# A change to a kernel

A Trainium2 kernel in raw Bass. Each change is traced through the code before it is run; then its result is given, and at the end why.

## The inputs

From the reference program:

~~~python
D_MODEL = 1024
BATCH = 1
SEQ = 512
DEPTH = 2
DEC_BATCH = 8
DEC_SEQ = 8
PAST_LEN = 1024
PAGE_SIZE = 128
N_A = DEPTH // 2
N_B = DEPTH - N_A
A_HEADS = 8
A_DK = 128
A_DV = 128
A_QK = A_HEADS * A_DK
A_VD = A_HEADS * A_DV
QKV_W = 2 * A_QK + A_VD
A_IN = QKV_W + A_VD + 2 * A_HEADS
A_CONV = 4
A_CHUNK = 64
B_HEADS = 8
B_DH = 64
B_VD = 2 * B_DH
B_QD = 2 * B_HEADS * B_DH
B_KVD = B_QD + B_HEADS * B_VD
ROPE_THETA = 10000.0
Q_BLOCK = 128
D_FF = 2816
F_CONV = 3
EPS = 1e-6
kernel_name = 'yoco_gdn_diffattn_convffn_step'
_drawn_inputs = setup_inputs
def setup_inputs(seed: int = 0) -> dict:
    key = jax.random.key(seed)
    ks = iter(jax.random.split(key, 40))
    f32 = jnp.float32
    def nrm(shape, scale):
        return jax.random.normal(next(ks), shape, f32) * scale
    def gain(shape):
        return 1.0 + nrm(shape, 0.02)
    n_pages = PAST_LEN // PAGE_SIZE
    n_used = DEC_BATCH * n_pages
    n_pool = n_used + max(n_used // 4, 1)
    page_table = jax.random.permutation(next(ks), n_pool)[:n_used].reshape(
        DEC_BATCH, n_pages).astype(jnp.int32)
    A = jax.random.uniform(next(ks), (N_A, A_HEADS), f32, 1.0, 16.0)
    dt = jnp.exp(jax.random.uniform(next(ks), (N_A, A_HEADS), f32, math.log(1e-3), math.log(1e-1)))
    return {
        'x_prompt': nrm((BATCH, SEQ, D_MODEL), 1.0),
        'x_sample': nrm((DEC_BATCH, DEC_SEQ, D_MODEL), 1.0),
        'state_delta': nrm((N_A, DEC_BATCH, A_HEADS, A_DK, A_DV), 0.1),
        'state_dconv': nrm((N_A, DEC_BATCH, A_CONV - 1, QKV_W), 1.0),
        'state_fconv': nrm((DEPTH, DEC_BATCH, F_CONV - 1, D_FF), 1.0),
        'cache_k': nrm((n_pool, PAGE_SIZE, 2 * B_HEADS, B_DH), 1.0),
        'cache_v': nrm((n_pool, PAGE_SIZE, B_HEADS, B_VD), 1.0),
        'page_table': page_table,
        'a_norm': gain((N_A, D_MODEL)),
        'a_w_in': nrm((N_A, D_MODEL, A_IN), D_MODEL ** -0.5),
        'a_conv_w': nrm((N_A, A_CONV, QKV_W), A_CONV ** -0.5),
        'a_A_log': jnp.log(A),
        'a_dt_bias': dt + jnp.log(-jnp.expm1(-dt)),
        'a_o_gain': gain((N_A, A_DV)),
        'a_w_out': nrm((N_A, A_VD, D_MODEL), A_VD ** -0.5),
        'kv_norm': gain((D_MODEL,)),
        'w_kv': nrm((D_MODEL, B_KVD), D_MODEL ** -0.5),
        'b_norm': gain((N_B, D_MODEL)),
        'b_w_q': nrm((N_B, D_MODEL, B_QD), D_MODEL ** -0.5),
        'b_lambda': nrm((N_B, 4, B_DH), 0.1),
        'b_subln': gain((N_B, B_VD)),
        'b_w_out': nrm((N_B, B_HEADS * B_VD, D_MODEL), (B_HEADS * B_VD) ** -0.5),
        'f_norm': gain((DEPTH, D_MODEL)),
        'f_w_up': nrm((DEPTH, D_MODEL, 2 * D_FF), D_MODEL ** -0.5),
        'f_conv_w': nrm((DEPTH, F_CONV, D_FF), F_CONV ** -0.5),
        'f_w_down': nrm((DEPTH, D_FF, D_MODEL), D_FF ** -0.5),
        'final_norm': gain((D_MODEL,)),
    }
def setup_inputs(seed=0):
    import zlib
    import numpy as np
    out = dict(_drawn_inputs(seed))
    spreads = {}
    factors = {'a_o_gain': 3.75, 'kv_norm': 2.85, 'b_norm': 5.566, 'b_subln': 6.295, 'final_norm': 2.79}
    for name, (base, spread) in spreads.items():
        noise = np.random.default_rng([zlib.crc32(name.encode()), seed]).standard_normal(out[name].shape)
        drawn = base * np.exp(spread * noise) if base else spread * noise
        out[name] = __import__('jax').numpy.asarray(drawn.astype(out[name].dtype))
    for name, factor in factors.items():
        out[name] = (out[name] * factor).astype(out[name].dtype)
    return out
~~~

## The kernel

This version passes the check below. Parts that the changes do not touch are left out, as marked.

~~~python
from contextlib import ExitStack
import concourse.bass as bass
from concourse import mybir
F32 = mybir.dt.float32
FR = mybir.dt.float32r
I32 = mybir.dt.int32
ALU = mybir.AluOpType
ACT = mybir.ActivationFunctionType
AX = mybir.AxisListType
P = 128
D = 1024
KB = D // P
SEQ = 512
NS = 8
TS = 8
ST = NS * TS
T = SEQ + ST
HALF = T // 2
TD = T + ST
NT = SEQ // P
H = 8
QKV = 3 * H * P
NQ = QKV // P
# ... lines 24 to 34 left out
SF = CF - 1 + TS
LA = SEQ + CA - 1 + NS * SA
LF = SEQ + CF - 1 + NS * SF
RA = NS * (CA - 1) + CA
# ... lines 39 to 45 stand in the diff
C_CAUSAL = 1424
C_NEW = 1552
C_COS = 2064
C_SIN = 2384
# ... lines 50 to 53 left out
O_ACC = O_HT + KB * T
O_SQ = O_ACC + T
O_RB = O_SQ + T
O_C = O_RB + T
# ... lines 58 to 60 left out
O_W = O_NT + 2 * KB * TD
O_R = O_W + 12288
END = 53144
def yoco_step(nc, io):
# ... lines 65 to 71 left out
    with ctx:
# ... lines 73 to 82 left out
        PS = ctx.enter_context(nc.psum_tensor("PS", [P, 8, 512], F32))
        def sem(name):
            return ctx.enter_context(nc.semaphore(name))
# ... lines 86 to 96 left out
        def at(off, *shape):
            n = size(shape)
            return shaped(place(off, n, F32), shape)
        def at_r(off, *shape):
            n = size(shape)
            return shaped(place(off, n, FR), shape)
        def as_f(off, *shape):
            n = size(shape)
            return shaped(place(off, n, FR).bitcast(F32), shape)
# ... lines 106 to 110 left out
        C = at(O_C, C_END)
        ident, ones = C[:, C_ID:C_ID + P], C[:, C_ONE:C_ONE + P]
        S = at(O_S, H, P)
        sm = [O_SM]
        def small(*shape):
            v = at(sm[0], *shape)
            n = 1
            for s in shape:
                n *= s
            sm[0] += n
            assert sm[0] <= O_S
            return v
        gT = small(KB, 6)
        hgT = small(2)
        eps = small(1)
        one = small(1)
        tick = small(1)
        bst, gst = [small(4) for _ in range(2)], [small(4) for _ in range(2)]
        alog, dtb = small(H), small(H)
        beta, gate = small(NT + 1, H), small(NT + 1, H)
        sp1, sp2, sp3 = small(NT + 1, H), small(NT + 1, H), small(NT + 1, H)
        betaS, gateS = small(4), small(4)
        rt = small(NT + 1)
        lamv = at(O_R + 14000, 4, 64)
        lamt = at(O_R + 14256, 2, 64)
        lams = small(2)
        lame = small(2)
        nlam = small(1)
        rowc = small(1)
# ... lines 140 to 147 stand in the diff
            def __init__(self, off, n, cols):
                w = KB * cols
                self.n = n
                self.raw = [at(off + i * w, KB, cols) for i in range(n)]
                self.raw2 = [at(off + i * w, w) for i in range(n)]
                self.hi = [at_r(off + (n + 2 * i) * w, KB, cols) for i in range(n)]
                self.lo = [at_r(off + (n + 2 * i + 1) * w, KB, cols) for i in range(n)]
                self.hi2 = [at_r(off + (n + 2 * i) * w, w) for i in range(n)]
                self.lo2 = [at_r(off + (n + 2 * i + 1) * w, w) for i in range(n)]
                self.hi_f = [as_f(off + (n + 2 * i) * w, w) for i in range(n)]
        inW = Slots(O_W, 2, P)
        oq = O_W + 6 * KB * P
        qkvT = at(oq, NQ, T)
        oz = oq + NQ * T
        zT = at(oz, H, T)
        o = oz + H * T
        X = at(oq, NT + 1, D)
        rowsG = at(oq + (NT + 1) * D, D)
        rowsH = at(oq + (NT + 2) * D, P)
        rowsI = at(oq + 6400, QKV)
        wab, wab_h, wab_l = at(oq + 9600, KB * 16), at_r(oq + 9728, KB * 16), at_r(oq + 9856, KB * 16)
        wab_hf = as_f(oq + 9728, KB * 16)
        wab_h3, wab_l3 = at_r(oq + 9728, KB, 16), at_r(oq + 9856, KB, 16)
# ... lines 171 to 175 left out
        gB = at(O_NT, 16, 512)
        gA = at(O_NT + 16 * 512, 16, 512)
        assert O_NT + 32 * 512 == oq
# ... lines 179 to 185 stand in the diff
        padF = [at(o + n * LF, LF) for n in range(2)]; o += 2 * LF
        cvF = [at(o + n * LF, LF) for n in range(2)]; o += 2 * LF
        cstF = at(o, NF, RF); o += NF * RF
# ... lines 189 to 195 left out
        QT = at(o, H, T); oh, oh_f = at_r(o, H, T), as_f(o, H, T); o += H * T
        OT = at(o, H, T); ol = at_r(o, H, T)
# ... lines 198 to 200 left out
        o += H * T
# ... lines 202 to 240 left out
        dve_ch, act_ch, pool_ch = sem("dve_ch"), sem("act_ch"), sem("pool_ch")
# ... lines 242 to 246 left out
        stgA = [sem("stgA0"), sem("stgA1")]
        stgP = [sem("stgP0"), sem("stgP1")]
        gpe = [sem("gpe0"), sem("gpe1")]
        gdv = [sem("gdv0"), sem("gdv1")]
# ... lines 251 to 257 stand in the diff
        s_out = sem("s_out")
        kv_mm, rope_read, rope_done, v_done, kt_tr, kt_ev = (sem(n) for n in (
            "kv_mm", "rope_read", "rope_done", "v_done", "kt_tr", "kt_ev"))
        lam_v, lam_e, lam_ok = sem("lam_v"), sem("lam_e"), sem("lam_ok")
        pq, psc, pmx, pex, pam, pat, pae, ppv, pov, pot, poe = (sem(n) for n in (
            "pq", "psc", "pmx", "pex", "pam", "pat", "pae", "ppv", "pov", "pot", "poe"))
# ... lines 264 to 270 left out
        def halves(bank):
            return PS[:, bank:bank + 2, 0:HALF]
        def two(v):
            return v.rearrange("p (a b) -> p a b", a=2)
        def bc(v, n):
            return v.unsqueeze(2).to_broadcast([v.shape[0], v.shape[1], n])
        def bu(v, n):
            return v.unsqueeze(1).to_broadcast([v.shape[0], n, v.shape[1]])
        def u4(v):
            return v.rearrange("p (u c) -> p u c", u=4)
        class Chain:
            def __init__(self, eng, s):
                self.eng, self.s, self.n, self.off = eng, s, 0, 0
            def link(self, ins):
                self.n += 1
                ins.then_inc(self.s, 1)
                self.eng.wait_ge(self.s, self.off + self.n)
            def enter(self, off):
                self.off, self.at = off, self.n
            def leave(self, per, count):
# ... lines 291 to 310 stand in the diff
                sp.dma_start(X[:, 0:NT, :], x_prompt[0].rearrange("(t p) d -> p t d", p=P)).then_inc(ld_x, 16)
                sp.dma_start(X[0:ST, NT, :], x_sample.rearrange("s t d -> (s t) d")).then_inc(ld_x, 16)
                for r, v in enumerate((a_norm[0:1], f_norm[0:1], kv_norm.unsqueeze(0), b_norm[0:1], f_norm[1:2],
# ... lines 314 to 327 left out
            def first_two(w, slots, sems):
                for n in range(2):
                    sp.dma_start(slots[n], w[:, :, n * P:(n + 1) * P]).then_inc(sems[n], 16)
            def stream(w, slots, sems, iters, done, base, started=False):
                if not started:
                    first_two(w, slots, sems)
                with sp.Fori(1, iters) as i:
                    for n in range(2):
                        sp.wait_ge(done, base + 2 * i + (n - 1))
                        sp.dma_start(slots[n], w[:, :, bass.ds(2 * P * i + n * P, P)]).then_inc(sems[n], 16)
# ... lines 338 to 341 left out
            sp.wait_ge(gdv[1], NT * len(R_DVE))
            sp.wait_ge(gac[1], NT * len(R_ACT))
            sp.wait_ge(gpl[1], NT * len(R_POOL))
# ... lines 345 to 352 left out
            for u in range(4):
                sp.wait_ge(s_upd, u + 1)
                for hh in range(2):
                    sp.dma_start(s_delta[0, :, 2 * u + hh].rearrange("s k v -> k s v"),
                                 SS[:, u, NS * hh:NS * (hh + 1), :]).then_inc(s_out, 16)
# ... lines 358 to 387 left out
            def out_kv(n):
                c = n % 2
                for t in range(NT + 1):
                    rows = P if t < NT else ST
                    m = 5 * c + t
                    if n < 2:
                        sp.wait_ge(rope_done, m + 1)
                        src, s = tok[m % 2][0:rows, :], out_k[m % 2]
                        kd, sd = p_k, s_k
                    else:
                        sp.wait_ge(v_done, m + 1)
                        src, s = (Vp[:, t, c * 512:(c + 1) * 512] if t < NT else Vn[0:ST, c * 512:(c + 1) * 512]), out_s
# ... lines 400 to 402 left out
                    sp.dma_start(dst, src).then_inc(s, 16)
# ... lines 404 to 453 left out
        def _(pe):
            def mm(out, lhsT, rhs, start=True, stop=True):
                return nc.tensor.matmul(out, lhsT, rhs, start=start, stop=stop)
            def tr(out, in_, n=P):
                return nc.tensor.transpose(out, in_, ident[0:n, 0:n])
# ... lines 459 to 462 left out
            tr(PS[:, 0, 48:50], rowsH[0:2, 0:P], 2).then_inc(ct_done, 1)
# ... lines 464 to 468 left out
            for m in range(KB):
# ... lines 470 to 474 left out
                tr(PS[:, b + 1, 0:ST], X[0:ST, NT, m * P:(m + 1) * P], ST).then_inc(xt_done, 1)
# ... lines 476 to 500 left out
            def channels(n2, w, wsem, wbase, src, kt, base):
# ... lines 502 to 523 left out
            for b in range(NQ):
                last = tr(PS[0:TA, b // 4, (b % 4) * P:(b % 4 + 1) * P], tailA[:, b, :])
            last.then_inc(tr_done, 1)
            pe.wait_ge(tr_evac, 1)
            def delta(groups, it, sample):
                cp = C_SAMPLE if sample else C_PROMPT
# ... lines 530 to 536 stand in the diff
                    for g in groups:
# ... lines 538 to 545 stand in the diff
                            return G[:, s, u * P:(u + 1) * P]
                        def bk(n, u):
                            return PS[:, b[n], u * P:(u + 1) * P]
                        gt = (gateS if sample else small_gate(g))
                        if r == 1:
                            for u in range(4):
                                mm(PS[:, b[0], u:u + 1], sl(SQK, u), ones[:, 0:1])
                                mm(PS[:, b[0], 4 + u:5 + u], sl(SQQ, u), ones[:, 0:1])
                            mm(PS[:, b[0], 8:12], U, gt)
                            mm(PS[:, b[0], 12:16], last_of, gt)
                            mm(PS[:, b[1], :], ones, G[:, GX, :])
                            for u in range(4):
                                tr(bk(2, u), sl(KS, u))
                            for u in range(4):
                                last = tr(bk(3, u), sl(VS, u))
# ... lines 561 to 621 left out
                        elif r == 14:
                            pe.wait_ge(ld_ss, 16 * 8)
                            for u in range(4):
                                for hs in range(16):
# ... lines 626 to 628 left out
                                    last = mm(out, SS[:, u, hs, :], G[:, QS:KHT + 1:KHT - QS, col:col + TS])
                            last.then_inc(s_prod, 1)
                            pe.wait_ge(s_prod_out, 1)
                            for u in range(4):
                                tr(bk(3, u), turned_prod[:, u, 0, :])
                                last = tr(bk(2, u), turned_prod[:, u, 1, :])
                        elif r == 15:
                            for u in range(4):
                                last = mm(bk(0, u), sl(TT, u), sl(ZZ, u))
                        elif r == 16:
                            for u in range(4):
                                last = mm(bk(1, u), sl(ATT, u), sl(VN, u))
                            if not sample:
                                for u in range(4):
# ... lines 643 to 649 stand in the diff
            pe.wait_ge(gates, 1)
            with pe.Fori(0, NT) as i:
                gtile = gate[:, bass.ds(i, 1), :].rearrange("p a h -> p (a h)")
                delta((0, 1), i, False)
            turned_prod = S.rearrange("p (u a) n -> p u a n", a=2)
            pe.wait_ge(s_gx, 1)
# ... lines 656 to 661 stand in the diff
                    pe.wait_ge(s_upd, u)
                for c in range(4):
# ... lines 664 to 671 stand in the diff
                pe.wait_ge(ld_rf, 32 * (l + 1))
                pe.wait_ge(cm_evac, B_WO[l] + 8 + 2)
                for j in range(NF):
                    last = tr(PS[:, 6, RF * j:RF * (j + 1)], rowsF[0:RF, j * P:(j + 1) * P], RF)
# ... lines 676 to 679 left out
                with pe.Fori(0, NF // 2) as i:
                    for j in range(2):
# ... lines 682 to 684 left out
                        for v in range(2):
                            pe.wait_ge(w_lo, 4 * i + (W_UP[l] + 2 * j + v + 1))
                            for h in range(2):
                                c = slice(h * HALF, (h + 1) * HALF)
# ... lines 689 to 738 left out
            with pe.Fori(0, H) as p:
                def scores(qt):
                    pe.wait_ge(pex, 4 * p + qt + 3)
# ... lines 742 to 744 left out
                    last.then_inc(psc, 1)
                def values(qt):
                    pe.wait_ge(pam, 4 * p + qt + 5)
                    pe.wait_ge(pae, 4 * p + qt + 3)
                    for kt in range(qt + 1):
                        last = tr(PS[:, 4 + qt % 2, kt * P:(kt + 1) * P], Am[qt % 2][:, kt * P:(kt + 1) * P])
                    last.then_inc(pat, 1)
                    pe.wait_ge(pae, 4 * p + qt + 5)
                    pe.wait_ge(poe, 4 * p + qt + 3)
# ... lines 754 to 756 left out
                    last.then_inc(ppv, 1)
                def turn(qt):
                    pe.wait_ge(pov, 4 * p + qt + 1)
                    tr(PS[:, 6 + qt % 2, P:2 * P], om[qt % 2]).then_inc(pot, 1)
# ... lines 761 to 773 left out
            pe.wait_ge(poe, 4 * H + 4)
# ... lines 775 to 853 left out
        def _(dve):
# ... lines 855 to 857 left out
            def copy(out, in_):
                return V.tensor_copy(out, in_)
            def tt(out, a, b, op):
                return V.tensor_tensor(out, a, b, op)
            V.memset(eps, EPS).then_inc(eps_set, 1)
# ... lines 863 to 871 left out
            def low(k, base, n):
                dve.wait_ge(xh_ready, base + k + 1)
                if n is None:
                    tt(xl[:, k, 0:T], hT[:, k, :], xh_f[:, k, 0:T], ALU.subtract).then_inc(xl_ready, 1)
# ... lines 876 to 878 left out
            def double(base):
                dve.wait_ge(xl_ready, base + 8)
                copy(xl[:, :, T:TD], xl_f[:, :, SEQ:T]).then_inc(dup, 1)
            for m in range(KB):
# ... lines 883 to 885 left out
                copy(hT[:, m, SEQ:T], PS[:, b + 1, 0:ST]).then_inc(h_ready, 1)
# ... lines 887 to 922 left out
            V.tensor_reduce(lams, lamt, AX.X, ALU.add).then_inc(lam_v, 1)
            dve.wait_ge(lam_e, 1)
            link(V.scalar_tensor_tensor(nlam, lame[:, 1:2], -LAM_INIT, lame[:, 0:1], ALU.add, ALU.subtract))
            V.scalar_tensor_tensor(rowc, C[:, C_MAP + 1:C_MAP + 2], nlam, C[:, C_MAP:C_MAP + 1], ALU.mult,
                                   ALU.add).then_inc(lam_ok, 1)
# ... lines 928 to 959 left out
            with dve.Fori(0, 4) as i:
                for n in range(2):
                    dve.wait_ge(cm_done, NQ + 2 * i + (n + 1))
                    tt(two(zT[:, bass.ds(2 * i + n, 1), :].rearrange("p a b -> p (a b)")), halves(2 * n),
                       two(rb), ALU.mult).then_inc(cm_evac, 1)
# ... lines 965 to 967 left out
            def delta(groups, it, sample):
                for r in range(1, ROUNDS + 1):
                    for g in groups:
                        if r not in R_DVE:
# ... lines 972 to 978 stand in the diff
                        def G4(s):
                            return u4(G[:, s, :])
                        def act(r_):
                            dve.wait_ge(gac[g], len(R_ACT) * it + upto(R_ACT, r_))
                        def pool(r_):
                            dve.wait_ge(gpl[g], len(R_POOL) * it + upto(R_POOL, r_))
                        dve.wait_ge(gpe[g], ROUNDS * it + r)
                        out = gdv[g]
                        if r == 1:
                            link(copy(gc[:, 0:4], b[0][:, 8:12]))
                            link(tt(gc[:, 4:8], b[0][:, 12:16], gc[:, 0:4], ALU.subtract))
                            copy(gc[:, 8:12], b[0][:, 12:16]).then_inc(stgD[g], 1)
                            for u in range(4):
                                ins = V.tensor_scalar(G[:, DD, u * P:(u + 1) * P], b[1][:, u * P:(u + 1) * P],
                                                      gc[:, u:u + 1], 0.0, ALU.subtract, ALU.max)
                            ins.then_inc(stgD[g], 1)
                            dve.wait_ge(stgE[g], it + 1)
                            link(V.scalar_tensor_tensor(nbe, ge[:, 0:4], -1.0, bt, ALU.mult, ALU.mult))
                            link(V.tensor_scalar(rqs, rr[:, 4:8], float(P) ** -0.5, None, ALU.mult))
                            link(tt(rqe, rqs, ge[:, 0:4], ALU.mult))
                            link(tt(G4(KH), u4(b[2]), bc(rr[:, 0:4], P), ALU.mult))
                            act(1)
# ... lines 1001 to 1007 stand in the diff
                            ins = tt(G[:, RR, :], b[2], G[:, DR, :], ALU.mult)
                        elif r == 4:
                            link(copy(G[:, ET, :], b[1]))
                            ins = tt(G4(PT), u4(b[1]), bu(ident, 4), ALU.add)
                        elif r == 5:
                            ins = copy(G[:, E2, :], b[2])
                        elif r in (6, 7, 8):
                            dve.wait_ge(gdv[g], len(R_DVE) * it + upto(R_DVE, r - 1))
                            ins = tt(G[:, PT, :], b[0], G[:, PT, :], ALU.add)
                        elif r == 9:
                            link(copy(G[:, NN, :], b[1]))
                            link(copy(G[:, NTT, :], b[2]))
                            ins = V.scalar_tensor_tensor(G4(YY), u4(b[2]), -1.0, bu(ident, 4), ALU.mult, ALU.add)
                        elif r == 10:
                            ins = copy(G[:, N2T, :], b[1])
                        elif r == 11:
                            dve.wait_ge(gdv[g], len(R_DVE) * it + upto(R_DVE, 9))
                            ins = tt(G[:, YY, :], b[2], G[:, YY, :], ALU.add)
                        elif r == 12:
                            dve.wait_ge(gdv[g], len(R_DVE) * it + upto(R_DVE, 11))
                            ins = tt(G[:, YY, :], b[0], G[:, YY, :], ALU.add)
                        elif r == 14:
                            pool(2)
                            link(tt(G4(ZZ), u4(b[2]), bc(nbe, P), ALU.mult))
# ... lines 1032 to 1057 stand in the diff
                btile = beta[:, bass.ds(i, 1), :].rearrange("p a h -> p (a h)")
# ... lines 1059 to 1072 stand in the diff
                    tt(two(hT[:, m, :]), halves(2 * (m % 2)), two(hT[:, m, :]), ALU.add).then_inc(cm_evac, 1)
                    if xbase is not None and m:
                        low(m - 1, xbase, n)
                if xbase is not None:
                    low(KB - 1, xbase, n)
            residual(B_WO[0], X_F[0], 1)
            def ffn(l):
# ... lines 1080 to 1087 left out
                with dve.Fori(0, NF // 2) as i:
                    ch.enter(8 * i)
                    for n in range(2):
# ... lines 1091 to 1113 left out
                        tt(blk[:, SEQ:T].rearrange("p (s x) -> p s x", s=NS),
                           cv[:, SEQ + CF - 1:LF].rearrange("p (s x) -> p s x", s=NS)[:, :, 0:TS],
                           v1[:, r:HALF].rearrange("p (s x) -> p s x", s=NS), ALU.mult).then_inc(up_act, 1)
# ... lines 1117 to 1126 left out
            def gain_in(n):
                dve.wait_ge(ld_kv[n % 2], 16 * (n // 2 + 1))
                w = kvW.raw[n % 2]
                tt(w, w, bc(gT[:, :, 2 if n < 8 else 3], 256), ALU.mult).then_inc(w_g, 1)
# ... lines 1131 to 1135 left out
            def rope(r, m, t, c):
# ... lines 1137 to 1154 left out
                tt(tok[r % 2][0:rows, :], ra[0:rows, :], rbb[0:rows, :], ALU.add).then_inc(rope_done, 1)
# ... lines 1156 to 1163 left out
            with dve.Fori(0, H) as p:
                ch.enter(PROMPT_LINKS * p)
                def soft(qt):
                    n = (qt + 1) * P
                    v = PS[:, 2 * (qt % 2):2 * (qt % 2) + 2, :]
                    dve.wait_ge(psc, 4 * p + qt + 5)
# ... lines 1170 to 1172 left out
                def mix(qt):
                    n = (qt + 1) * P
                    dve.wait_ge(pex, 4 * p + qt + 5)
                    link(V.reciprocal(rl[:, qt, :], lsum[:, qt, :]))
                    link(tt(rl[:, qt, 1:2], rl[:, qt, 1:2], nlam, ALU.mult))
                    dve.wait_ge(pat, 4 * p + qt + 3)
                    link(V.tensor_scalar(Am[qt % 2][:, 0:n], Pm[qt % 2][:, 0, 0:n], rl[:, qt, 0:1], None, ALU.mult))
                    V.scalar_tensor_tensor(Am[qt % 2][:, 0:n], Pm[qt % 2][:, 1, 0:n], rl[:, qt, 1:2],
                                           Am[qt % 2][:, 0:n], ALU.mult, ALU.add).then_inc(pam, 1)
                def head_out(qt):
                    dve.wait_ge(ppv, 4 * p + qt + 5)
                    copy(om[qt % 2], PS[:, 6 + qt % 2, 0:P]).then_inc(pov, 1)
                def head_turned(qt):
                    dve.wait_ge(pot, 4 * p + qt + 1)
                    copy(OT[:, bass.ds(p, 1), qt * P:(qt + 1) * P].rearrange("p a b -> p (a b)"),
                         PS[:, 6 + qt % 2, P:2 * P]).then_inc(poe, 1)
# ... lines 1189 to 1249 left out
            with dve.Fori(0, H) as p:
                dve.wait_ge(sl_rb, p + 1)
                v = OT[:, bass.ds(p, 1), :].rearrange("p a b -> p (a b)")
                V.scalar_tensor_tensor(v, v, hgT[:, 1:2], rbo, ALU.mult, ALU.mult).then_inc(sl_done, 1)
# ... lines 1254 to 1259 left out
            for t in range(NT + 1):
# ... lines 1261 to 1264 left out
                copy(two(ytok[t % 2][0:rows, :]), PS[0:rows, 2 + 2 * (t % 2):4 + 2 * (t % 2), :]).then_inc(yt_evac, 1)
        @block.scalar
        def _(act):
# ... lines 1268 to 1270 left out
            def f(out, in_, func, **kw):
                return A.activation(out, in_, func, **kw)
            def copy(out, in_):
                return A.activation(out, in_, ACT.Copy)
# ... lines 1275 to 1289 left out
            def high(k, n):
                if n is None:
                    copy(xh[:, k, 0:T], hT[:, k, :]).then_inc(xh_ready, 1)
                else:
                    A.activation(xh[:, k, 0:T], hT[:, k, :], ACT.Copy, scale=gT[:, k, n:n + 1]).then_inc(xh_ready, 1)
            def double(base):
                act.wait_ge(xh_ready, base + 8)
                copy(xh[:, :, T:TD], xh_f[:, :, SEQ:T]).then_inc(dup, 1)
# ... lines 1298 to 1315 left out
            f(sp2, sp2, ACT.Ln, bias=one).then_inc(ab_exp, 1)
            act.wait_ge(lam_v, 1)
            f(lame, lams, ACT.Exp).then_inc(lam_e, 1)
            with act.Fori(0, NQ // 2) as i:
                for n in range(2):
# ... lines 1321 to 1324 left out
                    blk = qkvT[:, bass.ds(2 * i + n, 1), :].rearrange("p a b -> p (a b)")
                    f(blk[:, 0:SEQ], cvA[n][:, 0:SEQ], ACT.Silu)
                    f(blk[:, SEQ:T].rearrange("p (s x) -> p s x", s=NS),
                      cvA[n][:, SEQ + CA - 1:LA].rearrange("p (s x) -> p s x", s=NS)[:, :, 0:TS],
                      ACT.Silu).then_inc(siluA, 1)
            for m in range(H):
# ... lines 1331 to 1334 left out
                act.wait_ge(cm_evac, NQ + m + 3)
                f(zT[:, m, :], zT[:, m, :], ACT.Silu).then_inc(z_act, 1)
            def delta(groups, it, sample):
# ... lines 1338 to 1344 stand in the diff
                                dst = G[:, s, :].rearrange("p (h n) -> p h n", h=H)
                            else:
                                src = qkvT[:, hq + 4 * g:hq + 4 * g + 4, bass.ds(it * P, P)]
                                dst = u4(G[:, s, :])
                            f(dst, src, fn).then_inc(stgA[g], 1)
                for r in range(1, ROUNDS + 1):
                    for g in groups:
                        if r not in R_ACT:
# ... lines 1353 to 1367 stand in the diff
                        elif r == 4:
                            ins = copy(G[:, ATT, :], b[0])
                        elif r == 5:
                            ins = copy(G[:, E2T, :], b[3])
                        elif r == 6:
                            link(copy(G[:, E4, :], b[1]))
                            ins = copy(G[:, E4T, :], b[2])
                        elif r == 7:
                            ins = copy(G[:, E8, :], b[1])
                        elif r == 9:
                            ins = copy(G[:, DI, :], b[3])
                        elif r == 10:
                            ins = copy(G[:, N2, :], b[0])
                        elif r == 11:
                            ins = copy(G[:, N4, :], b[3])
                        elif r == 13:
# ... lines 1384 to 1393 stand in the diff
                            act.wait_ge(s_out, 16)
                            copy(S.rearrange("p (b c) n -> p b (c n)", b=2), PS[:, 4:6, :]).then_inc(s_prod_out, 1)
            with act.Fori(0, NT) as i:
                ch.enter(DELTA_ACT * i)
                delta((0, 1), i, False)
                ch.leave(DELTA_ACT, NT)
            act.wait_ge(s_dec, 1)
            link(f(egS.rearrange("p a b -> p (a b)"), PS[:, 7, 0:64], ACT.Exp))
# ... lines 1402 to 1407 stand in the diff
                    act.wait_ge(ld_wo[n], PER_WO * l + 16)
                    weights(w, n)
                if l == 0:
# ... lines 1411 to 1444 left out
            def turned(r):
# ... lines 1446 to 1448 left out
                src = PS[:, 5 + r % 2, :].rearrange("p (q n) -> p q n", q=4)
                if t < NT:
                    copy(dst[:, 4 * c:4 * c + 4, t * P:(t + 1) * P], src).then_inc(kt_ev, 1)
                elif r < 10:
                    copy(KTn[:, 4 * c:4 * c + 4, :], src[:, :, 0:ST]).then_inc(kt_ev, 1)
                else:
                    copy(QT[:, 4 * c:4 * c + 4, SEQ:T], src[:, :, 0:ST]).then_inc(kt_ev, 1)
# ... lines 1456 to 1462 left out
            for n in range(6):
# ... lines 1464 to 1468 left out
                if n in (2, 3):
                    for t in range(NT + 1):
# ... lines 1471 to 1474 left out
                        A.activation(dst, PS[0:rows, t, :], ACT.Copy, scale=rt[0:rows, t:t + 1]).then_inc(v_done, 1)
# ... lines 1476 to 1482 left out
            with act.Fori(0, H) as p:
                def ex(qt):
                    n = (qt + 1) * P
                    act.wait_ge(pmx, 4 * p + qt + 1)
                    act.wait_ge(pam, 4 * p + qt + 3)
                    for m in range(2):
                        last = f(Pm[qt % 2][:, m, 0:n], PS[:, 2 * (qt % 2) + m, 0:n], ACT.Exp, bias=nmx[:, qt, m:m + 1],
                                 scale=0.125, accum_out=lsum[:, qt, m:m + 1])
                    last.then_inc(pex, 1)
                def at_(qt):
                    n = (qt + 1) * P
                    act.wait_ge(pat, 4 * p + qt + 5)
                    act.wait_ge(ppv, 4 * p + qt + 3)
                    copy(ATm[qt % 2][:, 0:n], PS[:, 4 + qt % 2, 0:n]).then_inc(pae, 1)
# ... lines 1497 to 1528 left out
            with act.Fori(0, H) as p:
# ... lines 1530 to 1532 left out
                f(rbo, rbo, ACT.Exp, scale=-0.5).then_inc(sl_rb, 1)
# ... lines 1534 to 1541 left out
        def _(pool):
# ... lines 1543 to 1545 left out
            def copy(out, in_):
                return G_.tensor_copy(out, in_)
            def mul(out, a, b):
                return G_.tensor_tensor(out, a, b, ALU.mult)
            def take_wait():
                link(mul(tick, eps, eps))
            def squares(n, loop, ready, base):
# ... lines 1553 to 1568 left out
                pool.sem_inc(acc_ready, 1)
# ... lines 1570 to 1572 left out
            def out_product(l, w):
# ... lines 1574 to 1583 left out
                pool.sem_inc(acc_ready, 1)
# ... lines 1585 to 1588 left out
            with pool.Fori(0, NQ // 2) as i:
                ch.enter(2 * i)
                for n in range(2):
# ... lines 1592 to 1595 left out
                    dst = tailA[:, bass.ds(2 * i + n, 1), :].rearrange("p a b -> p (a b)")
# ... lines 1597 to 1603 left out
            def delta(groups, it, sample):
                cp = C_SAMPLE if sample else C_PROMPT
                M = [C[:, cp + P * n:cp + P * (n + 1)] for n in range(4)]
                for g in groups:
                    G = gA if g == 0 else gB
                    gt = gateS if sample else gst[g]
                    pool.wait_ge(gfree[g], it + 1)
                    take_wait()
# ... lines 1612 to 1618 stand in the diff
                        else:
                            src = qkvT[:, hq + 4 * g:hq + 4 * g + 4, bass.ds(it * P, P)]
                            dst = u4(G[:, s, :])
                        copy(dst, src).then_inc(stgP[g], 1)
                    mul(u4(G[:, GX, :]), bu(M[0], 4), bc(gt, P)).then_inc(stgP[g], 1)
# ... lines 1624 to 1640 stand in the diff
                            pool.wait_ge(gpe[g], ROUNDS * it + 14)
                            Sg = S[:, 4 * g:4 * g + 4, :]
                            if sample:
                                pool.sem_inc(gpl[g], 1)
# ... lines 1645 to 1658 stand in the diff
            pool.wait_ge(s_zero, 1)
            pool.wait_ge(cm_evac, B_IN + 34)
            pool.wait_ge(out_rows, 32)
            for g in range(2):
                pool.sem_inc(gfree[g], 1)
            with pool.Fori(0, NT) as i:
                ch.enter(DELTA_POOL * i)
                gtile = gate[:, bass.ds(i, 1), :].rearrange("p a h -> p (a h)")
                btile = beta[:, bass.ds(i, 1), :].rearrange("p a h -> p (a h)")
                delta((0, 1), i, False)
                ch.leave(DELTA_POOL, NT)
            seq16 = C[:, C_SEQ16:C_SEQ16 + 16]
            mul(gx16, bc(gateS, 16), bu(seq16, 4)).then_inc(s_gx, 1)
            delta((0,), NT, True)
            pool.wait_ge(gac[0], (NT + 1) * len(R_ACT))
# ... lines 1674 to 1681 stand in the diff
                    low(upW, n, W_UP[l] + n)
                pool.wait_ge(rb_ready, 2 + 2 * l)
                def pair(i, n, more, idx):
# ... lines 1685 to 1691 left out
                    dst = (tailF[:, bass.ds(2 * i + n, 1), :] if more else tailF[:, 2 * i + n:2 * i + n + 1, :]
# ... lines 1693 to 1700 left out
                    mul(v, v, rb[:, SEQ:T].rearrange("p (s x) -> p s x", s=NS)).then_inc(up_scl, 1)
# ... lines 1702 to 1716 left out
            with pool.Fori(0, H) as p:
                ch.enter(1 * p)
                pool.wait_ge(psc, 4 * p + 4)
# ... lines 1720 to 1725 left out
            pool.wait_ge(poe, 4 * H + 4)
            link(G_.memset(QD, 0.0))
            def place(s, dyn):
                for m in range(2):
                    r = slice(64 * m, 64 * m + 64)
                    src = QT[r, :, bass.ds(SEQ + TS * s, TS)] if dyn else QT[r, :, SEQ + TS * s:SEQ + TS * (s + 1)]
# ... lines 1732 to 1741 left out
            mul(sqo, OT[:, 0, :], OT[:, 0, :]).then_inc(sl_sq, 1)
            with pool.Fori(1, H) as p:
# ... lines 1744 to 1748 left out
                mul(sqo, v, v).then_inc(sl_sq, 1)
# ... lines 1750 to 1806 left out
~~~

## The check

Each version is built for the chip and then run in the instruction-level simulator with its race detector on. The run must end, and the outputs must be finite and agree with the reference within bounds. A version can fail by a data race, a semaphore race, a deadlock, NaN or inf, wrong values, a read of memory that it has not written, or a refusal by the build. The simulator fills memory that was never written with NaN and refuses most reads of bytes that still belong to an earlier tile.

## Change 1, to the kernel above

~~~diff
--- before.py
+++ after.py
@@ -39,7 +39,7 @@
 RF = NS * (CF - 1) + CF
 TA = (NS + 1) * (CA - 1)
 TF = (NS + 1) * (CF - 1)
-DELTA_LINKS, DELTA_ACT, DELTA_POOL, PROMPT_LINKS = 30, 10, 10, 20
+DELTA_LINKS, DELTA_ACT, DELTA_POOL, PROMPT_LINKS = 28, 8, 8, 20
 C_ID, C_ONE, C_PROMPT, C_SAMPLE = 0, 128, 256, 768
 C_SAME = 1280
 C_SEQ16 = 1408
@@ -140,8 +140,7 @@
         gx16 = small(4, 16)
         egS = small(4, 16)
         taps = [small(RA) for _ in range(2)]
-        gs = [[small(12), small(12), small(8), small(8), small(4), small(4), small(4), small(4), small(4),
-               small(4)] for _ in range(2)]
+        gs = [[small(12), small(12), small(8), small(8), small(4), small(4), small(4)] for _ in range(2)]
         mx, nmx, lsum, rl = small(4, 2), small(4, 2), small(4, 2), small(4, 2)
         dmx, dnm, dl, drl = small(2), small(1), small(2), small(2)
         class Slots:
@@ -179,7 +178,8 @@
         SS = at(O_NT, 4, 16, P)
         woutA = Slots(o, 2, P)
         vexp = at(oq, 4, 16, P)
-        zh, zh_f, zl = at_r(oq + 8192, H, T), as_f(oq + 8192, H, T), at_r(oz, H, T)
+        osq = at(oq + 2 * H * T, H, T)
+        zh, zh_f, zl = at_r(oq + 2 * H * T, H, T), as_f(oq + 2 * H * T, H, T), at_r(oz, H, T)
         upW = Slots(O_W, 4, P)
         o = O_R
         actT = at(o, NF, T); o += NF * T
@@ -251,7 +251,9 @@
         gac = [sem("gac0"), sem("gac1")]
         gpl = [sem("gpl0"), sem("gpl1")]
         gfree = [sem("gfree0"), sem("gfree1")]
-        stgD, stgE, stgF = ([sem(f"stg{c}{g}") for g in range(2)] for c in "DEF")
+        stgD, stgE = ([sem(f"stg{c}{g}") for g in range(2)] for c in "DE")
+        o_out = [sem("o_out0"), sem("o_out1")]
+        z_sq, z_mm, z_ln, z_rb, z_out = sem("z_sq"), sem("z_mm"), sem("z_ln"), sem("z_rb"), sem("z_out")
         s_zero, s_dec, s_prod, s_prod_out, s_upd_mm, s_upd = (sem(n) for n in (
             "s_zero", "s_dec", "s_prod", "s_prod_out", "s_upd_mm", "s_upd"))
         s_gx, s_vexp, s_decay = sem("s_gx"), sem("s_vexp"), sem("s_decay")
@@ -291,20 +293,21 @@
                 assert self.n - self.at == per, (self.n - self.at, per)
                 self.n, self.off = self.at + per * count, 0
         R_DVE = [1, 3, 4, 5, 6, 7, 8, 9, 10, 11, 12, 14, 16, 17]
-        R_ACT = [1, 2, 4, 5, 6, 7, 9, 10, 11, 13, 15, 16]
-        R_POOL = [1, 2, 14, 16]
+        R_ACT = [1, 2, 4, 5, 6, 7, 9, 10, 11, 13, 15]
+        R_POOL = [1, 2, 14]
         ROUNDS = 17
         def upto(rounds, r):
             return sum(1 for x in rounds if x <= r)
         (QS, KS, VS, DD, DA, DE, DR, KD, KHT, EE, RR, ATT, ET, PT, E2, E2T) = range(16)
-        KH, AM_, E4, E4T, E8, NN, NTT, DI, YY, N2, N2T, N4, TT, ZZ, TQ, VN, OO, OSQ, ON = (
-            KS, KS, DD, DA, DE, DR, EE, ET, E2, E2T, DD, DA, DE, RR, KS, DR, EE, ET, DD)
-        SQK, SQQ, GX = DD, DA, DE
+        KH, AM_, E4, E4T, E8, NN, NTT, DI, YY, N2, N2T, N4, TT, ZZ, TQ, VN, OO = (
+            KS, KS, DD, DA, DE, DR, EE, ET, E2, E2T, DD, DA, DE, RR, ET, DR, EE)
+        SQK, SQQ, GX = DD, DA, E2T
+        R_FREE = 14
         block = ctx.enter_context(nc.Block())
         @block.sync
         def _(sp):
             for s, n in ((cm_evac, 2), (siluA, 2), (tailA_done, 2), (up_act, 2), (up_tail, 2), (d_o, 1),
-                         (psc, 4), (pex, 4), (pam, 4), (pat, 4), (pae, 4), (ppv, 4), (poe, 4)):
+                         (o_out[0], 1), (o_out[1], 1), (psc, 4), (pex, 4), (pam, 4), (pat, 4), (pae, 4), (ppv, 4), (poe, 4)):
                 sp.sem_inc(s, n)
             with nc.allow_non_contiguous_dma(reason="small rows"):
                 sp.dma_start(C, consts).then_inc(ld_c, 16)
@@ -530,7 +533,7 @@
                 U = C[:, cp:cp + P]
                 last_of = C[:, C_SAME:C_SAME + P] if sample else ones
                 def before(g, r):
-                    for s, rounds in ((gdv[g], R_DVE), (gac[g], R_ACT), (gpl[g], R_POOL)):
+                    for s, rounds in ((gdv[g], R_DVE), (gac[g], R_ACT)):
                         if r in rounds:
                             pe.wait_ge(s, len(rounds) * it + upto(rounds, r))
                 for r in range(1, ROUNDS + 1):
@@ -538,8 +541,9 @@
                         G = gA if g == 0 else gB
                         b = [4 * g + n for n in range(4)]
                         if r == 1:
-                            pe.wait_ge(stgA[g], 3 * it + 3)
-                            pe.wait_ge(stgP[g], 3 * it + 3)
+                            pe.wait_ge(stgA[g], 4 * it + 4)
+                            pe.wait_ge(stgP[g], 2 * it + 2)
+                            pe.wait_ge(o_out[g], it + 1)
                         else:
                             before(g, r - 1)
                         def sl(s, u):
@@ -643,7 +647,7 @@
                                     last = mm(bk(2, u), sl(KD, u), sl(VN, u))
                         elif r == 17:
                             for u in range(4):
-                                last = tr(bk(3, u), sl(ON, u))
+                                last = tr(bk(3, u), sl(OO, u))
                         last.then_inc(gpe[g], 1)
             def small_gate(g):
                 return gtile[:, 4 * g:4 * g + 4]
@@ -656,6 +660,13 @@
             pe.wait_ge(gdv[1], NT * len(R_DVE))
             mm(PS[:, 7, 0:64], ones, gx16.rearrange("p a b -> p (a b)")).then_inc(s_dec, 1)
             delta((0,), NT, True)
+            for m in range(H):
+                pe.wait_ge(z_sq, m + 1)
+                if m >= 2:
+                    pe.wait_ge(z_ln, m - 1)
+                for h in range(2):
+                    last = mm(PS[:, 2 * (m % 2) + h, 0:HALF], ones, osq[:, m, h * HALF:(h + 1) * HALF])
+                last.then_inc(z_mm, 1)
             for u in range(4):
                 pe.wait_ge(s_vexp, u + 1)
                 if u:
@@ -664,8 +675,6 @@
                     last = mm(PS[:, 4 + c, :], gA[:, KD, u * P:(u + 1) * P],
                               vexp[:, u, 4 * c:4 * c + 4, :].rearrange("p a n -> p (a n)"))
                 last.then_inc(s_upd_mm, 1)
-            pe.wait_ge(gdv[0], (NT + 1) * len(R_DVE))
-            pe.wait_ge(gdv[1], NT * len(R_DVE))
             pe.wait_ge(xl_ready, X_Z + 8)
             channels3(4, woutA, W_WO[0], zh, zl, B_WO[0])
             def ffn(l):
@@ -972,7 +981,7 @@
                             continue
                         G = gA if g == 0 else gB
                         b = [PS[:, 4 * g + n, :] for n in range(4)]
-                        (gc, ge, ssl, rr, nbe, rqs, rqe, so, sor, eds) = gs[g]
+                        (gc, ge, ssl, rr, nbe, rqs, rqe) = gs[g]
                         cp = C_SAMPLE if sample else C_PROMPT
                         M = [C[:, cp + P * n:cp + P * (n + 1)] for n in range(4)]
                         bt = betaS if sample else btile[:, 4 * g:4 * g + 4]
@@ -1001,7 +1010,7 @@
                             link(tt(G4(DA), G4(DD), bc(rqs, P), ALU.mult))
                             ins = tt(G4(DA), G4(DA), bu(M[1], 4), ALU.mult)
                         elif r == 3:
-                            pool(2)
+                            pool(1)
                             dve.wait_ge(gdv[g], len(R_DVE) * it + 1)
                             link(tt(G[:, AM_, :], b[1], G[:, DA, :], ALU.mult))
                             link(tt(G[:, EE, :], b[2], G[:, DE, :], ALU.mult))
@@ -1032,26 +1041,28 @@
                             link(tt(G4(TQ), u4(b[3]), bc(rqe, P), ALU.mult))
                             ins = tt(G[:, ZZ, :], G[:, ZZ, :], G[:, VS, :], ALU.add)
                         elif r == 16:
-                            tt(G[:, OO, :], b[1], G[:, TQ, :], ALU.add).then_inc(stgD[g], 1)
+                            ins = tt(G[:, OO, :], b[1], G[:, TQ, :], ALU.add)
                             if not sample:
                                 pool(14)
                                 Sg = S[:, 4 * g:4 * g + 4, :].rearrange("p a n -> p (a n)")
-                                link(tt(Sg, Sg, b[2], ALU.add))
-                            dve.wait_ge(stgF[g], it + 1)
-                            ins = V.tensor_reduce(so, G4(OSQ), AX.X, ALU.add)
+                                ins = tt(Sg, Sg, b[2], ALU.add)
                         elif r == 17:
-                            z = zT[:, 4 * g:4 * g + 4, bass.ds(it * P, P)] if not sample else None
                             if sample:
                                 z = zT[:, :, SEQ:T].rearrange("p (u a) n -> p u a n", a=2)
+                                q = osq[:, :, SEQ:T].rearrange("p (u a) n -> p u a n", a=2)
                                 for a in range(2):
                                     za = z[:, :, a, :]
                                     src = b[3].rearrange("p (u a n) -> p u a n", u=4, a=2)[:, :, a, :]
-                                    ins = V.scalar_tensor_tensor(za, src, hgT[:, 0:1], za, ALU.mult, ALU.mult)
-                                    if a == 0:
-                                        link(ins)
+                                    V.scalar_tensor_tensor(za, src, hgT[:, 0:1], za, ALU.mult, ALU.mult)
+                                    ins = copy(q[:, :, a, :], src)
                             else:
-                                ins = V.scalar_tensor_tensor(z, u4(b[3]), hgT[:, 0:1], z, ALU.mult, ALU.mult)
+                                z = zT[:, 4 * g:4 * g + 4, bass.ds(it * P, P)]
+                                V.scalar_tensor_tensor(z, u4(b[3]), hgT[:, 0:1], z, ALU.mult, ALU.mult)
+                                ins = copy(osq[:, 4 * g:4 * g + 4, bass.ds(it * P, P)], u4(b[3]))
                         ins.then_inc(out, 1)
+                        if r == 17:
+                            dve.wait_ge(gdv[g], len(R_DVE) * it + len(R_DVE))
+                            dve.sem_inc(o_out[g], 1)
             dve.wait_ge(z_act, 8)
             with dve.Fori(0, NT) as i:
                 ch.enter(DELTA_LINKS * i)
@@ -1059,14 +1070,24 @@
                 delta((0, 1), i, False)
                 ch.leave(DELTA_LINKS, NT)
             delta((0,), NT, True)
-            for m in range(H):
+            def z_low(m):
                 dve.wait_ge(xh_ready, X_Z + m + 1)
                 tt(zl[:, m, :], zT[:, m, :], zh_f[:, m, :], ALU.subtract).then_inc(xl_ready, 1)
-            for u in range(4):
+            def state(u):
                 dve.wait_ge(s_upd_mm, u + 1)
-                dve.wait_ge(s_decay, u + 1)
                 v = SS[:, u].rearrange("p (c a) n -> p c (a n)", c=4)
                 tt(v, v, PS[:, 4:8, :], ALU.add).then_inc(s_upd, 1)
+            for u in range(4):
+                tt(SS[:, u], SS[:, u], bc(egS[:, u, :], P), ALU.mult).then_inc(s_decay, 1)
+            dve.wait_ge(s_decay, 4)
+            for m in range(H):
+                dve.wait_ge(z_rb, m + 1)
+                tt(zT[:, m, :], zT[:, m, :], osq[:, m, :], ALU.mult).then_inc(z_out, 1)
+                if m:
+                    z_low(m - 1)
+                if m % 2 == 0:
+                    state(m // 2)
+            z_low(H - 1)
             def residual(base, xbase=None, n=None):
                 for m in range(KB):
                     dve.wait_ge(cm_done, base + m + 1)
@@ -1338,7 +1359,8 @@
                 for g in groups:
                     G = gA if g == 0 else gB
                     act.wait_ge(gfree[g], it + 1)
-                    for hq, slots in ((0, ((QS, ACT.Copy), (SQQ, ACT.Square))), (H, ((SQK, ACT.Square),))):
+                    for hq, slots in ((0, ((QS, ACT.Copy), (SQQ, ACT.Square))), (H, ((SQK, ACT.Square),)),
+                                      (2 * H, ((VS, ACT.Copy),))):
                         for s, fn in slots:
                             if sample:
                                 src = qkvT[:, hq:hq + 8, SEQ:T]
@@ -1353,15 +1375,15 @@
                             continue
                         G = gA if g == 0 else gB
                         b = [PS[:, 4 * g + n, :] for n in range(4)]
-                        (gc, ge, ssl, rr, nbe, rqs, rqe, so, sor, eds) = gs[g]
+                        (gc, ge, ssl, rr, nbe, rqs, rqe) = gs[g]
                         act.wait_ge(gpe[g], ROUNDS * it + r)
                         if r == 1:
                             link(copy(G[:, VS, :], b[3]))
-                            act.wait_ge(stgD[g], 3 * it + 1)
+                            act.wait_ge(stgD[g], 2 * it + 1)
                             link(f(ssl, b[0][:, 0:8], ACT.Ln, bias=eps))
                             link(f(rr, ssl, ACT.Exp, scale=-0.5))
                             f(ge, gc, ACT.Exp).then_inc(stgE[g], 1)
-                            act.wait_ge(stgD[g], 3 * it + 2)
+                            act.wait_ge(stgD[g], 2 * it + 2)
                             ins = f(G[:, DD, :], G[:, DD, :], ACT.Exp, scale=-1.0)
                         elif r == 2:
                             ins = copy(G[:, KHT, :], b[0])
@@ -1384,10 +1406,6 @@
                             ins = copy(G[:, TT, :], b[1])
                         elif r == 15:
                             ins = copy(G[:, VN, :], b[0])
-                        elif r == 16:
-                            act.wait_ge(gdv[g], len(R_DVE) * it + upto(R_DVE, 16))
-                            link(f(sor, so, ACT.Ln, bias=eps, scale=1.0 / P))
-                            ins = f(sor, sor, ACT.Exp, scale=-0.5)
                         ins.then_inc(gac[g], 1)
                         if sample and r == 13:
                             act.wait_ge(s_prod, 1)
@@ -1402,6 +1420,15 @@
             delta((0,), NT, True)
             act.wait_ge(gdv[0], (NT + 1) * len(R_DVE))
             for m in range(H):
+                f(osq[:, m, :], osq[:, m, :], ACT.Square).then_inc(z_sq, 1)
+            for m in range(H):
+                act.wait_ge(z_mm, m + 1)
+                f(two(osq[:, m, :]), halves(2 * (m % 2)), ACT.Ln, bias=eps, scale=1.0 / P).then_inc(z_ln, 1)
+            act.wait_ge(z_ln, H)
+            for m in range(H):
+                f(osq[:, m, :], osq[:, m, :], ACT.Exp, scale=-0.5).then_inc(z_rb, 1)
+            for m in range(H):
+                act.wait_ge(z_out, m + 1)
                 copy(zh[:, m, :], zT[:, m, :]).then_inc(xh_ready, 1)
             def out_product(l, w, wfree):
                 for n in range(2):
@@ -1612,7 +1639,7 @@
                     if not sample:
                         copy(gst[g], gtile[:, 4 * g:4 * g + 4])
                         link(copy(bst[g], btile[:, 4 * g:4 * g + 4]))
-                    for s, hq in ((KS, H), (VS, 2 * H)):
+                    for s, hq in ((KS, H),):
                         if sample:
                             src = qkvT[:, hq:hq + 8, SEQ:T]
                             dst = G[:, s, :].rearrange("p (h n) -> p h n", h=H)
@@ -1624,17 +1651,17 @@
                 for r in R_POOL:
                     for g in groups:
                         G = gA if g == 0 else gB
-                        (gc, ge, ssl, rr, nbe, rqs, rqe, so, sor, eds) = gs[g]
+                        (gc, ge, ssl, rr, nbe, rqs, rqe) = gs[g]
                         bt = betaS if sample else bst[g]
                         def G4(s):
                             return u4(G[:, s, :])
                         if r == 1:
                             pool.wait_ge(gac[g], len(R_ACT) * it + 1)
-                            link(mul(G4(VS), G4(VS), bc(bt, P)))
                             link(mul(G4(DE), G4(DD), bc(bt, P)))
                             link(mul(G4(DR), G4(DE), bu(M[3], 4)))
                             ins = mul(G4(DE), G4(DE), bu(M[2], 4))
                         elif r == 2:
+                            mul(G4(VS), G4(VS), bc(bt, P))
                             pool.wait_ge(gdv[g], len(R_DVE) * it + 1)
                             ins = mul(G4(KD), G4(KH), bc(ge[:, 4:8], P))
                         elif r == 14:
@@ -1645,14 +1672,9 @@
                                 continue
                             else:
                                 ins = mul(Sg, Sg, bc(ge[:, 8:12], P))
-                        elif r == 16:
-                            pool.wait_ge(stgD[g], 3 * it + 3)
-                            mul(G[:, OSQ, :], G[:, OO, :], G[:, OO, :]).then_inc(stgF[g], 1)
-                            pool.wait_ge(gac[g], len(R_ACT) * it + upto(R_ACT, 16))
-                            ins = mul(G4(ON), G4(OO), bc(sor, P))
                         ins.then_inc(gpl[g], 1)
                 for g in groups:
-                    pool.wait_ge(gdv[g], len(R_DVE) * (it + 1))
+                    pool.wait_ge(gdv[g], len(R_DVE) * it + upto(R_DVE, R_FREE))
                     pool.sem_inc(gfree[g], 1)
             pool.wait_ge(gates, 1)
             pool.wait_ge(tr_evac, 1)
@@ -1674,8 +1696,6 @@
             for u in range(4):
                 v = gA[:, VN, u * P:(u + 1) * P]
                 mul(vexp[:, u], bu(v, 16), bc(seq16, P)).then_inc(s_vexp, 1)
-            for u in range(4):
-                mul(SS[:, u], SS[:, u], bc(egS[:, u, :], P)).then_inc(s_decay, 1)
             out_product(0, woutA)
             def ffn(l):
                 for n in range(4):
~~~

### Trace

1. Hunks in order.
 - Link constants 30/10/10 become 28/8/8.
 - `gs` shrinks from ten tiles to seven.
 - `osq` appears at `oq + 2*H*T`, and `zh` moves there.
 - `stgF` goes; `o_out` and `z_*` semaphores appear.
 - `R_ACT` and `R_POOL` lose 16. `OSQ`/`ON` go, `TQ` moves KS to ET, `GX` moves DE to E2T, `R_FREE = 14`.
 - `sp` gives `o_out` one initial increment each.
 - PE: `before` drops `gpl`; round 1 waits on `stgA` 4it+4, `stgP` 2it+2 and `o_out`; round 17 transposes `OO`; a z norm loop enters; two `gdv` waits go.
 - DVE: round 3 `pool(2)` becomes `pool(1)`; rounds 16 and 17 are rewritten; the tail interleaves z products and state updates and takes over the decay.
 - ACT: stages VS, loses round 16, gains the z norm.
 - Pool: no longer stages VS, moves the VS times beta product to round 2, loses round 16, releases `gfree` after DVE round 14.

2. Link counts. ACT per group: round 1 links VS, `ssl`, `rr`; round 6 links one. 4 × 2 = 8, as set. Pool per group: `take_wait`, the `bst` copy, and two in round 1, so 4 × 2 = 8. DVE loses only `link(tt(Sg, ...))` per prompt group: 30 − 2 = 28. These agree.

3. Staging counts. ACT does QS, SQQ, SQK, VS: four `stgA` increments, wait 4it+4. Pool does KS and GX: two `stgP` increments, wait 2it+2. `stgD` has two per trip (`gc` copy, DD subtraction), and ACT waits 2it+1 and 2it+2. At it = 0, 2 and 4 these are 4/2/1,2, then 12/6/5,6, then 20/10/9,10. `o_out` starts at 1 and gains one per trip, and PE waits it+1: 1, 3, 5. Consistent.

4. Early release. Question: does staging of trip i+1 overwrite something rounds 15 to 17 of trip i still read? Staged slots are QS 0, KS 1, VS 2, DD 3, DA 4, E2T 15. Round 15 reads TT (DE 5) and ZZ (RR 10). Round 16 reads ATT 11, VN (DR 6), KD 7 and TQ (now ET 12), and writes OO (EE 9). Round 17 reads OO. No overlap. VS is last read by `ins = tt(G[:, ZZ, :], G[:, ZZ, :], G[:, VS, :], ALU.add)`, the instruction that increments `gdv` for round 14, and upto(R_DVE, 14) = 12 is what `gfree` waits for. The PE reads of N2, N2T and N4 are in left-out lines, but their products are consumed by DVE or ACT through round 13, and DVE round 14 follows PE round 14. This closes on the printed waits.

5. PSUM on the next trip. PE round 1 writes bank b[3], which DVE round 17 reads. `dve.wait_ge(gdv[g], ... + len(R_DVE))` precedes `dve.sem_inc(o_out[g], 1)`, and PE waits on `o_out`. Bank 3 is ordered.

6. Space for `osq`. T = 576, so `oq + 2*H*T` is `oq + 9216`, exactly the third head group of `qkvT` (rows 16 to 23). `vexp` ends at `oq + 8192`. Round 17 of trip i writes columns of tile i, and ACT's VS staging of trip i+1 reads tile i+1 columns; tile i's VS staging finished before PE round 1. Every column is written: prompt tiles by trips 0 to 3, SEQ:T by the sample trip. No collision.

7. Pool dependences after `before` lost `gpl`. Question: which orders did PE carry for others through `gpl`? In the earlier code PE entered round 3 only after `before(g, 2)`, which waited for pool round 2, and DVE round 3 repeated that with `pool(2)`. Both are now gone for round 2.

8. Pool round 2 reads: `ins = mul(G4(KD), G4(KH), bc(ge[:, 4:8], P))`, after waiting for `gac` round 1 (in its round 1) and `gdv` +1. `KH` is KS, slot 1. DVE round 3 writes `link(tt(G[:, AM_, :], b[1], G[:, DA, :], ALU.mult))`. Counting names against values in the new tuple: KH = KS, AM_ = KS, E4 = DD, and so on to the seventeenth, OO = EE. So AM_ is also slot 1, the same 512 columns on the same group tile.

9. What does DVE wait for before that write? `gpe[g]` at round 3, `pool(1)` which is `gpl` ≥ 3it + 1, and `gdv` ≥ 14it + 1. For it = 0, `gpl[0]` ≥ 1 is met by pool round 1; the KD product raises it to 2. `gpe` round 3 needs `before(g, 2)`: round 2 is not in R_DVE, so only `gac` round 2 counts, and that is the ACT copy of `KHT` from b[0]. The ACT chain waits on PE alone there. Nothing in that chain waits for pool round 2.

10. Could the left-out PE lines of rounds 2 and 3 hold a wait on `gpl`? They are not printed and the diff does not touch them. The earlier `before` already supplied that wait, and the purpose of KD, printed in round 16, gives round 3 no reason for one. So an unseen edge is unlikely.

11. Is the overlap reachable? Pool's order is round 1 g0, round 1 g1, round 2 g0. Round 2 of g0 therefore stands behind three 512-column products for g1, which themselves wait for `gac[1]`, and now also behind the added VS product. DVE, PE and ACT can meanwhile run round 2 and round 3 of g0. The Trainium skill's overview says engines run in parallel and synchronize only through semaphores. DVE can overwrite KH before or during the KD read, giving AM_ times decay in KD and a wrong state. The race holds for each group and trip, the sample trip included.

12. Remaining places. VS times beta on pool in round 2 follows `gac` +1, after ACT's linked VS copy, and DVE round 14 keeps `pool(2)`, so that move is ordered. `ge` and `Sg`: DVE round 16 keeps `pool(14)`, and the later `o_out` reaches ACT's rewrite of `ge` through PE round 1. The z norm: squares precede `z_mm`; PE reuses banks 0 to 3 from m = 2 after `z_ln` m−1; `z_ln` = 8 precedes the Exp pass; `z_rb` precedes the product. The zh copy of head m follows `z_out` m+1, which ends the osq read of that head. State banks 4 to 7 are separate from the norm's banks 0 to 3. `state(u)` follows the wait `s_decay` ≥ 4. No second fault shows.

13. Weighing: the counts, the early slot release and the z norm hold. The first fault met is the unordered pair in slot KS, pool's read of KH in round 2 against DVE's write of AM_ in round 3, left open by `pool(1)` together with the reduced `before`. The race detector is expected to report it in the first trip; wrong state values would follow otherwise.

Verdict before the run: it fails with a data race (chance of passing: 6 in 100).

### Result

The version failed with a data race.

~~~text
RaceCondition: Single-core race (core 0)
WRITE(f19372_8192_133) without proper synchronization with prior op READ(f19372_8192_133) which is Pool instruction #144, but this WRITE is only synchronized with Pool instructions through #139.
Prior Instruction I-8303 :  PL TensorTensor wait:S[gdv0]>=R[Pool_tmp_8300] out=[dt.float32@f19372_8192_133_set+3588:[[8196, 128], [1, 512]]] in=[dt.float32@f19372_8192_133_set+516:[[8196, 128], [1, 512]], dt.float32@f9556_12_89_set+8:[[16, 128], [1, 4], [0, 128]]] op=AluOpType.mult  update:S[gpl0]++1
Current Instruction I-5935 : DVE TensorTensor wait:S[gdv0]>=R[DVE_tmp_5932] out=[dt.float32@f19372_8192_133_set+516:[[8196, 128], [1, 512]]] in=[dt.float32@PS_set+512:[[4096, 128], [1, 512]], dt.float32@f19372_8192_133_set+2052:[[8196, 128], [1, 512]]] op=AluOpType.mult  update:S[dve_ch]++1
~~~

## Trying a fix

Steps 8 to 11 found this: I-8303 is Pool's KD product reading slot KS (+516); I-5935 is DVE's AM_ write there. Pool #144 lies beyond #139, covered by `pool(1)`. A repair can supply round 2's count; `pool(2)` suffices and leaves PE's reduced `before` intact.

~~~diff
--- before.py
+++ after.py
@@ -1011,5 +1011,5 @@
                             ins = tt(G4(DA), G4(DA), bu(M[1], 4), ALU.mult)
                         elif r == 3:
-                            pool(1)
+                            pool(2)
                             dve.wait_ge(gdv[g], len(R_DVE) * it + 1)
                             link(tt(G[:, AM_, :], b[1], G[:, DA, :], ALU.mult))
~~~

`pool(2)` makes DVE wait for `gpl` at 3it + 2, the increment on the KD product itself, so the AM_ write follows that read on every trip. Pool round 2 needs only `gac` and `gdv` from round 1, so no cycle arises, and no link count changes. The remaining risk is a second fault that the first one hid: early staging, the `osq` columns, or the interleaved z and state tail. Chance of passing: 82 in 100.

The patched version passed the check.

The check's pass confirms the ordering of I-8303 and I-5935 in simulation; the patched version was not run on a chip. The patch cures the fault: `pool(2)` waits for the KD product itself. It gives up one line of the change and the overlap of DVE round 3 with Pool round 2, the VS product included. `gpl` put back into PE's `before` would also order the pair, but would hold PE.

## Why change 1 failed

The rule is the code's own: slot `KS` holds both `KH` and `AM_`, so Pool's read of `KH` must finish before DVE writes `AM_`. In the passing kernel `pool(2)`, backed by `gpl` in PE's `before`, protected the pair.

A second edge hung on the same wait. In the sample trip Pool round 14 raises `gpl` by a bare `sem_inc` behind only a `gpe` wait, and that increment must not stand in for round 2's. With `pool(2)` back, PE round 14 follows DVE round 3, which follows the completion of Pool round 2, so the bare increment comes too late to do so.

A chip can be harmed too: engines run in parallel and only semaphores order them, so `KD` could take `AM_` values.

The trace in hindsight. The forecast was right. Steps 8 to 11 decided it. The result settles step 10's guess about unprinted PE lines: no unseen wait ordered the pair.

Step 12 is false, for the failing version, in "DVE round 14 keeps `pool(2)`, so that move is ordered". In the sample trip that wait needs 3·4 + 2 = 14. Pool round 1 makes 13, and `pool.sem_inc(gpl[g], 1)`, guarded only by `gpe`, can make 14 with round 2 in flight. The closing "No second fault shows" of step 12 falls with it. No run reported this second fault: the first run stopped in a prompt trip, since both waits in its message compare with a register, which only the loop's trips need. By the code, the patched version closes it too, because its round 3 wait lies ahead of PE round 14.

To carry over. When a change lowers a semaphore wait or drops a semaphore from a shared wait helper, list every pair of accesses that the wait ordered, those through slot aliases included, and check that the remaining waits still order each pair. Check too that no later increment can satisfy a remaining wait before the increments that the wait is meant to count.
